# A change to a kernel

A Trainium2 kernel in raw Bass. Each change is traced through the code before it is run; then its result is given, and at the end why.

## The inputs

From the reference program:

~~~python
D_MODEL = 1024
BATCH = 1
SEQ = 256
DEPTH = 1
D_CONV = D_MODEL // 2
D_POOL = D_MODEL // 2
D_SC = D_MODEL // 2
CONV_A_K = 31
SC_K = 3
POOL_WINDOWS = (2, 4, 8, 16)
N_POOL_GROUPS = len(POOL_WINDOWS)
POOL_GROUP_DIM = D_POOL // N_POOL_GROUPS
POOL_OUT_DIM = D_MODEL // N_POOL_GROUPS
MAX_WINDOW = max(POOL_WINDOWS)
N_BRANCH = 3
PROJ_SPLITS = (D_CONV, 2 * D_CONV, 2 * D_CONV + D_POOL, 2 * D_CONV + D_POOL + D_SC,
               2 * D_CONV + D_POOL + 2 * D_SC, 2 * D_CONV + D_POOL + 3 * D_SC)
D_IN_PROJ = 2 * D_CONV + D_POOL + 3 * D_SC + N_BRANCH * D_MODEL
N_MEM = 256
XATTN_HEADS = 4
XATTN_HEAD_DIM = D_MODEL // XATTN_HEADS
MOE_GROUPS = 4
EXPERTS_PER_GROUP = 4
N_EXPERTS = MOE_GROUPS * EXPERTS_PER_GROUP
EXPERT_TOP_K = 2
D_EXPERT = D_MODEL // 4
EPS = 1e-6
GRID_W = 64
ATT_HEADS = 8
ATT_KV_HEADS = 2
ATT_HEAD_DIM = 64
ATT_Q_DIM = ATT_HEADS * ATT_HEAD_DIM
ATT_KV_DIM = ATT_KV_HEADS * ATT_HEAD_DIM
ATT_BLOCK = 128
ROPE_THETA = 10000.0
X_HEADS = 4
def setup_inputs(seed=0):
    out = dict(first_inputs(seed))
    for name, value in second_inputs(seed + 1).items():
        if name != "x":
            out[name + "_2"] = value
    return out
def setup_inputs(seed=0):
    import zlib
    import numpy as np
    out = dict(_drawn_inputs(seed))
    spreads = {}
    factors = {'pool_scale': 3.448,
     'norm_x_g': 8.0,
     'norm_mem_g': 3.503,
     'b_rg': 28.109,
     'b_re': 22.265,
     'q_norm_g_2': 8.0,
     'k_norm_g_2': 6.54,
     'conv_b_2': 3.912,
     'hg_lb_2': 2.778,
     'hg_out_norm_g_2': 3.006}
    for name, (base, spread) in spreads.items():
        noise = np.random.default_rng([zlib.crc32(name.encode()), seed]).standard_normal(out[name].shape)
        drawn = base * np.exp(spread * noise) if base else spread * noise
        out[name] = jnp.asarray(drawn.astype(out[name].dtype))
    for name, factor in factors.items():
        out[name] = (out[name] * factor).astype(out[name].dtype)
    return out
~~~

## The kernel

This version passes the check below. Parts that the changes do not touch are left out, as marked.

~~~python
from contextlib import ExitStack
import numpy as np
import concourse.bass as bass
from concourse import mybir
ALU = mybir.AluOpType
ACT = mybir.ActivationFunctionType
F32 = mybir.dt.float32
F32R = mybir.dt.float32r
BF16 = mybir.dt.bfloat16
I32 = mybir.dt.int32
AX_X = mybir.AxisListType.X
P = 128
# ... lines 13 to 19 left out
SPLIT = 4
# ... lines 21 to 29 left out
EXPERTS = 16
# ... lines 31 to 35 left out
C_WIN = 0
C_K1 = C_WIN + 24
C_V1 = C_K1 + 4
C_POOL = C_V1 + 3
C_MERGE = C_POOL + 1
C_V1B = C_MERGE + 4
C_WO = C_V1B + 1
C_Q1 = C_WO + 4
C_XO1 = C_Q1 + 4
C_K2 = C_XO1 + 4
C_MOE = C_K2 + 1
C_V2 = C_MOE + 3 * EXPERTS
C_WIN2 = C_V2 + 2
C_FILL = C_WIN2 + 13
C_WO2 = C_FILL + 4
C_V2B = C_WO2 + 4
C_Q2 = C_V2B + 1
C_XO2 = C_Q2 + 4
C_FFN = C_XO2 + 4
CHUNKS = C_FFN + 3 * FSTEPS
HALVES = 2 * CHUNKS
NATIVE = frozenset((*range(4), 2 * C_K1, 2 * C_K1 + 1, 2 * C_POOL, 2 * C_POOL + 1,
                    *range(2 * C_K2, 2 * C_K2 + 2), *range(2 * C_FILL, 2 * C_FILL + 8), 2 * C_V2B, 2 * C_V2B + 1,
                    *range(2 * C_FFN, 2 * C_FFN + 4)))
WIN_ORDER = (0, 2, 1, 3, 4, 5, 6, 7, 10, 11, 8, 9, *range(12, 24))
WIN2_ORDER = (0, 1, 2, 5, 6, 7, 8, 3, 4, 9, 10, 11, 12)
U_K2 = 24 + 4 + 8 + 8 + 4 + 4 + 8 + 4
U_V2 = U_K2 + 1
U_WIN2 = U_V2 + 2
U_ATT1 = U_K2 - 4 - 8
U_GQA = U_WIN2 + 13 + 7 + 8
BETWEEN = (2, 2, 2, 2, 2, 2, 1, 2)
U_WO2 = U_GQA + QH + QH // 2 + sum(BETWEEN)
U_V2B = U_WO2 + 4
U_ATT2 = U_V2B + 1 + 4
U_XO2 = U_ATT2 + 8
U_FFN = U_XO2 + 4
# ... lines 73 to 84 stand in the diff
def slot_gate(p, i):
    return (0, 4, 1, 2 + i)[p]
def banks(p, i):
    return (4, 2, 4, 2 * i)[p]
FIRST_PASS = [sum(len(windows(p)) for p, _ in EXPERT_ORDER[:n]) for n in range(EXPERTS + 1)]
def gate_half(n):
    return 2 * C_MOE + (6 * n - 2 if n else 0)
def down_half(n):
    return 2 * C_MOE + (6 * n + 8 if n < EXPERTS - 1 else 6 * n + 4)
def gate_at(n, h):
    return gate_half(n) + h
def down_at(n, f):
    return down_half(n) + f
MOE_HALVES = {}
for _n, (_p, _j) in enumerate(EXPERT_ORDER):
    for _h in range(4):
        MOE_HALVES[gate_at(_n, _h)] = (_p, 6 * _j + _h)
    for _h in range(2):
# ... lines 103 to 109 stand in the diff
for _c in range(HALVES):
    _slot = min(slots_for(_c), key=lambda i: (_last.get(i, -1), i))
    SLOT.append(_slot)
    SLOT_BEFORE.append(_last.get(_slot))
    if _c not in NATIVE:
        _last[_slot] = _c
# ... lines 116 to 122 stand in the diff
def sum_tiles(k):
    return SUM_TILES.get(k, (0,))
def folded(k, i=0):
    return sum(len(sum_tiles(x)) for x in range(k)) + i + 1
def roots(k):
    return k - sum(x < k for x in BY_COLUMNS)
def freed(n):
    return n - sum(u in ACT_UNITS for u in range(n))
SMALL = {}
_at = 0
for _name, _n in (("mix_g", 8), ("pool_s", 8), ("x_g", 8), ("mem_g", 8), ("ffn_g", 8), ("f_g", 8),
                  ("conv_b", 4), ("ln_g", 4), ("ln_b", 4), ("c_w", 4 * C_K), ("conv_w", 4 * CONV_K),
                  ("pre_mix_g", 8), ("post_mix_g", 8), ("pre_x_g", 8), ("mem2_g", 8), ("post_x_g", 8),
                  ("pre_ffn_g", 8), ("post_ffn_g", 8), ("hg_g", 1), ("q_g", 1), ("k_g", 1),
                  ("lb", 16), ("ffn_w", 16 * FSTEPS)):
    SMALL[_name] = _at
    _at += _n
NSMALL = _at
CONST = {}
_at = 0
for _name, _n in (("ident", 128), ("rcnt", 4 * PADW), ("cos", T), ("sin", T), ("rot", 128),
                  ("dup", 256), ("qk_sum", 5 * 10), ("hg_sum", 16),
                  ("prio", 8)):
    CONST[_name] = _at
    _at += _n
NCONST = _at
MOE = {}
_at = 0
for _name, _n in (("slot", SLOTS), ("earlier", P), ("bias", 20), ("group", 4), ("tie", 4), ("row", 4)):
    MOE[_name] = _at
    _at += _n
NMOE = _at
def build(nc, stream, xt_in, memt_in, mem2t_in, small_in, const_in, mask_in, router_in, moe_in, gain_in, out_rows):
    ctx = ExitStack()
    with ctx:
        def sb(name, shape, dt=F32):
            return ctx.enter_context(nc.sbuf_tensor(name, shape, dt))
# ... lines 160 to 164 left out
        wh = sb("wh", [P, SPLIT, HW], F32R)
        wl = sb("wl", [P, SPLIT, HW], F32R)
# ... lines 167 to 220 left out
        def high_of(c):
            return wh[:, SLOT[c], :] if SLOT[c] < SPLIT else more[SLOT[c] - SPLIT][0][:]
        def low_of(c):
            return wl[:, SLOT[c], :] if SLOT[c] < SPLIT else more[SLOT[c] - SPLIT][1][:]
# ... lines 225 to 234 left out
        class Region:
            def __init__(self, start=0):
                self.at = start
            def __call__(self, *dims):
# ... lines 239 to 244 left out
                elif len(dims) == 3:
# ... lines 246 to 372 left out
        half_done = sem("half_done")
# ... lines 374 to 510 left out
        assert PASS % RAW == 0 and PASS % SPLIT == 0
# ... lines 512 to 515 left out
            def upto(self, c):
                while self.next <= min(c, HALVES - 1):
                    self.issue(self.next, 0)
                    self.skip_to(self.next + 1)
# ... lines 520 to 566 left out
        def _(sp):
            group_at = {}
            def load(c):
                if c in MOE_HALVES:
# ... lines 571 to 576 left out
                    src = stream[bass.ds(group_at[p] * 24 + (2 * C_MOE + h), 1)].rearrange("a p w -> (a p) w")
# ... lines 578 to 586 left out
            for c in range(RAW, HALVES):
                b = c - RAW
                if b in NATIVE:
                    sp.wait_ge(half_done, b + 1)
# ... lines 591 to 600 left out
        def _(pe):
# ... lines 602 to 621 left out
            def project(n, x):
                u = units.take()
                free_bank(u)
                for j in range(2):
                    c = 2 * n + j
                    wait_split(c)
                    columns(psum[:, u % UNITS, j * T:(j + 1) * T], SLOT[c], x).then_inc(half_done, 1)
            def project_rows(n, x):
                u = units.take()
                free_bank(u)
                for j in range(2):
# ... lines 633 to 642 left out
                    last.then_inc(half_done, 1)
            def project_two(n, x, ready):
                u0 = units.take(2)
                free_bank(u0 + 1)
                for i, m, end in ((0, 0, 1), (1, 0, 1), (2, 0, 1), (0, 1, 2), (1, 1, 2), (2, 1, 2), (3, 0, 2),
# ... lines 648 to 658 left out
                    if m == 3:
                        last.then_inc(half_done, 1)
# ... lines 661 to 670 left out
            def native_two(n, u0):
# ... lines 672 to 688 left out
                for i in range(4):
# ... lines 690 to 696 left out
                    last.then_inc(half_done, 1)
            def project_mix_two(n):
# ... lines 699 to 715 left out
                for i in range(4):
# ... lines 717 to 721 left out
                    product(i, (2, 3), stop=True).then_inc(half_done, 1)
            def two_units(n, x, u0, wait_tile=None):
                def part(m, end=None):
# ... lines 725 to 727 left out
                    for i in range(4):
# ... lines 729 to 738 left out
                        if end == 4:
                            last.then_inc(half_done, 1)
# ... lines 741 to 759 left out
            def row_stats(k, beside=None, meanwhile=None):
# ... lines 761 to 763 left out
                for i, c in enumerate((*sum_tiles(k), 6, 7)):
                    if c < 6:
                        pe.wait_ge(sq_folded, folded(k, i))
                    elif c == 6:
# ... lines 768 to 783 left out
            def attention(base, heads, group, scores, values, between=None):
# ... lines 785 to 794 left out
                def turn(h):
# ... lines 796 to 807 left out
                    elif h + SB < heads:
# ... lines 809 to 843 left out
            def project_native(n, x, tile_ready=None, between=None):
                u = units.take()
                free_bank(u)
                for j in range(2):
# ... lines 848 to 859 left out
                    last.then_inc(half_done, 1)
                    if between and j == 0:
                        between()
            def native_rows(n, x, u):
                products = [(j, t, kk) for j in range(2) for t in range(TT) for kk in range(DK // 2)]
                def part(start, stop):
                    if start == 0:
                        free_bank(u)
                    for j, t, kk in products[start:stop]:
# ... lines 869 to 874 left out
                        if t == TT - 1 and kk == DK // 2 - 1:
                            last.then_inc(half_done, 1)
# ... lines 877 to 910 left out
            for m in range(4):
                u = units.take()
                free_bank(u)
                for j in range(2):
                    last = matmul(psum[:, u % UNITS, j * T:(j + 1) * T],
                                  raw[:, (2 * C_POOL + 1) % RAW, m * 256 + j * P:m * 256 + (j + 1) * P], pT[:, m, :], True, True)
                    if m == 3:
                        last.then_inc(half_done, 1)
                if m < 3:
                    last.then_inc(pool_full, 1)
            for m in range(4):
                for i, (high, low, ready) in enumerate(((cy_h, cy_l, c_split), (ay_h, ay_l, a_split))):
# ... lines 923 to 927 left out
                    for j in range(2):
                        for k in range(4):
                            w = slice(k * 256 + j * P, k * 256 + (j + 1) * P)
                            last = three(psum[:, u % UNITS, j * T:(j + 1) * T], wh[:, SLOT[c], w], wl[:, SLOT[c], w],
                                         high[:, k, :], low[:, k, :], k == 0, k == 3)
                    last.then_inc(half_done, 1)
# ... lines 934 to 949 left out
            def key(start, stop):
                for i in range(start, stop):
# ... lines 952 to 957 left out
                    if k == DK - 1:
                        last.then_inc(half_done, 1)
# ... lines 960 to 1016 left out
            def gather_other(j):
                if j >= 4:
                    pe.wait_ge(gather_act if other_by_act(j - 4) else gather_dve, other_taken(j - 4))
                elif j == 3:
                    pe.wait_ge(gather_dve, 2)
                elif j == 0:
                    pe.wait_ge(act_free, act_count(U_K2))
                k = j // 2
                x = (turn_h, turn_l)[j % 2]
                for t in range(TT):
                    last = matmul(psum[:, j % 4, 0:SLOTS - P], x[:, t, k * P:(k + 1) * P], slot_of[:, t, P:SLOTS],
                                  t == 0, t == TT - 1)
                last.then_inc(gathered, 1)
            def gates_and_others():
                gather_other(3)
                for t in range(TT):
                    matmul(psum[:, 4, t * P:(t + 1) * P], dest[:, t:t + 1].to_broadcast([P, P]), ident, True, True)
                gather_other(0)
                pe.wait_ge(gates_ready, 1)
                for w in range(4):
                    for t in range(TT):
                        last = matmul(psum[:, 4, T + 4 * w:T + 4 * (w + 1)], f32(slot_of[:, t, w * P:(w + 1) * P]),
                                      g4a[:, t, :], t == 0, t == TT - 1)
                    if w == 3:
                        last.then_inc(gates_summed, 1)
                    if w:
                        gather_other(w + 3)
                gather_other(7)
            pe.wait_ge(slot_rest, TT)
            gather_other(1)
            gather_other(2)
            def two_products(out, a, b_h, b_l, start, stop):
                matmul(out, a, b_h, start, False)
                return matmul(out, a, b_l, False, stop)
            def up_and_gate(n, hs=range(4)):
                p, _ = EXPERT_ORDER[n]
                for h in hs:
                    c = gate_at(n, h)
# ... lines 1055 to 1061 stand in the diff
                        if h == 0 and q >= 2:
                            pe.wait_ge(hid_split, q - 1)
                        if h == 3 and p == 3 and w == 3:
                            last.then_inc(first_done, 1)
                        for kk in range(2):
                            k = 2 * h + kk
                            col = slice(kk * 512, (kk + 1) * 512)
                            if p == 0:
                                last = two_products(psum[:, 6 + q % 2, :], slots[:, 0, k, 0:P],
                                                    high_of(c)[:, col], low_of(c)[:, col], k == 0, k == DK - 1)
                            else:
                                last = three(psum[:, 6 + q % 2, :], slots[:, 0, k, w * P:(w + 1) * P],
                                             slots[:, 1, k, w * P:(w + 1) * P], high_of(c)[:, col], low_of(c)[:, col],
                                             k == 0, k == DK - 1)
                    last.then_inc(half_done, 1)
            def turn_hidden(n, i=0):
                q = FIRST_PASS[n] + i
                rows = FEW if EXPERT_ORDER[n][0] == 0 else P
                pe.wait_ge(hid_made, q + 1)
                for f in range(2):
                    last = nc.tensor.transpose(psum[:, 6 + q % 2, f * P:f * P + rows],
                                               hid[0:rows, q % 2, f * P:(f + 1) * P], ident[0:rows, 0:rows])
                last.then_inc(hid_turned, 1)
            def expert_down(n, fs):
                p, j = EXPERT_ORDER[n]
                if n == 0:
                    pe.wait_ge(gates_taken, 1)
                elif p == 2 and j == 0:
                    pe.wait_ge(y_split, 1)
                for f in fs:
                    c = down_at(n, f)
                    wait_split(c)
                    for i, q in enumerate(range(FIRST_PASS[n], FIRST_PASS[n + 1])):
                        pe.wait_ge(hid_split, q + 1)
                        for h in range(2):
                            col = slice(h * 512, (h + 1) * 512)
                            start, stop = j == 0 and f == 0 and p != 1, j == 3 and f == 1 and p != 1
                            if p == 0:
                                last = two_products(psum[:, banks(p, i) + h, :], hid_h[:, q % 4, f, :],
                                                    high_of(c)[:, col], low_of(c)[:, col], start, stop)
                            else:
                                last = three(psum[:, banks(p, i) + h, :], hid_h[:, q % 4, f, :], hid_l[:, q % 4, f, :],
                                             high_of(c)[:, col], low_of(c)[:, col], start, stop)
                    last.then_inc(half_done, 1)
            def scatter(w):
                pe.wait_ge(y_split, max(w + 1, 2))
                for o in range(DK):
                    out = psum[:, ACC + o // 2, (o % 2) * T:(o % 2 + 1) * T]
                    for h in range(2):
                        last = matmul(out, slots[:, h, o, w * P:(w + 1) * P], back[:, w, :],
                                      w == 0 and o % 2 == 0 and h == 0, w == 3 and h == 1,
                                      skip_group_check=True)
                    if w == 3 and o % 2:
                        last.then_inc(sum_done, 1)
            for n in range(EXPERTS):
                p = EXPERT_ORDER[n][0]
# ... lines 1118 to 1138 stand in the diff
                    if not few:
                        expert_down(n - 1, (1,))
                    if p == 3:
                        turn_hidden(n, 1)
            expert_down(EXPERTS - 1, (0, 1))
            pe.wait_ge(back_ready, 1)
            for w in range(4):
                scatter(w)
            def steps(first_chunk, count, per_pass):
                u0 = units.n
                def product(a, t, k, tok, w, c, half):
                    return matmul(psum[:, ACC + 2 * tok + half, :], a[:, t % 2, k, tok * P:(tok + 1) * P],
                                  w[:, SLOT[c], half * 512:(half + 1) * 512], False, False, skip_group_check=True)
                def down(c0, t, i):
                    pe.wait_ge(fact_high, i * 2 + (t + 1))
                    for k in range(2):
                        pe.wait_ge(hi_ready, i * per_pass + split_count(c0 + k))
                        for tok in range(TT):
                            for half in range(2):
                                product(act_h, t, k, tok, wh, c0 + k, half)
                    pe.wait_ge(fact_ready, i * 2 + (t + 1))
                    for k in range(2):
                        for tok in range(TT):
                            for half in range(2):
                                product(act_l, t, k, tok, wh, c0 + k, half)
                    for k in range(2):
                        pe.wait_ge(low_ready, i * per_pass + split_count(c0 + k))
                        for tok in range(TT):
                            for half in range(2):
                                last = product(act_h, t, k, tok, wl, c0 + k, half)
                        last.then_inc(half_done, 1)
                def down_last(c0, t):
                    pe.wait_ge(low_ready, split_count(c0 + 1))
                    pe.wait_ge(fact_high, t + 1)
                    for half in range(2):
                        for w in (wh, wl):
                            for k in range(2):
# ... lines 1176 to 1194 left out
                def step(t, i):
                    c0 = 2 * (first_chunk + 2 + 3 * t)
                    for q in range(2):
                        u = u0 + 2 * t + q
                        pe.wait_ge(unit_free, i * UNITS + freed(U_FFN) + u - UNITS + 1 - U_FFN + q)
                        for j in range(2):
                            c = c0 + 2 * q + j
                            pe.wait_ge(low_ready, i * per_pass + split_count(c))
                            columns(psum[:, u % UNITS, j * T:(j + 1) * T], SLOT[c], xg).then_inc(half_done, 1)
# ... lines 1204 to 1220 left out
            def level(i):
                h = 2 ** (i - 1) if i else 0
                for hp in range(2):
# ... lines 1224 to 1228 left out
                    for hd in (2 * hp, 2 * hp + 1):
                        for c in range(2):
# ... lines 1231 to 1233 left out
                            elif i < 8:
# ... lines 1235 to 1293 left out
            def fill(i, tokens=(0, 1)):
# ... lines 1295 to 1299 left out
                elif j == 0:
# ... lines 1301 to 1313 left out
                if tokens[-1] == TT - 1:
                    last.then_inc(half_done, 1)
# ... lines 1316 to 1392 left out
        def _(act):
# ... lines 1394 to 1409 left out
                act.wait_ge(stats_done, k + 1)
                if k:
                    act.wait_ge(rstd_ready, k)
                if columns:
                    fn(cols[:, 0, :], psum[:, STAT, T:T + TT], ACT.Sqrt, scale=1.0 / D, bias=eps[:])
                fn(std[:], psum[:, stat_bank(k), 0:T], ACT.Sqrt, scale=1.0 / D, bias=eps[:]).then_inc(std_ready, 1)
            def root_columns(k):
                act.wait_ge(stats_done, k + 1)
                fn(cols[:, 0, :], psum[:, STAT, T:T + TT], ACT.Sqrt, scale=1.0 / D, bias=eps[:]).then_inc(cols_root, 1)
            def square_bank(k, m, bank):
                if m == 0:
                    act.wait_ge(stats_done, k)
                    fn(cols[:, 0, 0:1], eps[:], ACT.Sqrt)
                fn(sq[:, 2 * m:2 * m + 2, :], bank, ACT.Square).then_inc(sq_ready, 1)
            def take_scaled(y, m, bank, gain_name, done):
                for j in range(2):
                    last = fn(y[:, 2 * m + j, :], bank[:, j, :], ACT.Copy, scale=sm(gain_name, 2 * m + j))
                last.then_inc(done, 1)
            def out_units(k, chunk, unit, gain_name, beyond):
                for m in range(4):
                    high.upto(min(2 * (chunk + m) + 5, 2 * chunk + 7) if m < 3 else beyond)
                    act.wait_ge(half_done, 2 * (chunk + m) + 2)
                    square_bank(k, m, unit_view(unit + m))
                    take_scaled(yT, m, unit_view(unit + m), gain_name, act_free)
                root_columns(k)
            def next_input(n, k, name, base):
                for m in range(4):
                    q = slice(2 * m, 2 * m + 2)
                    act.wait_ge(x_new, base + m + 1)
                    if m:
                        for c in (2 * m, 2 * m + 1):
                            fn(xgf[:, c, :], xT[:, c, :], ACT.Copy, scale=sm(name, c)).then_inc(xg_made, 1)
                    act.wait_ge(xg_made, DK * n + 2 * m + 2)
                    nc.scalar.copy(xh[:, q, :], xgf[:, q, :]).then_inc(xg_high, 1)
                    square_part(k, m, xT)
            def round_high(c, i):
                act.wait_ge(landed[c % RAW], i * PASS_LANDED + 16 * (c // RAW + 1))
# ... lines 1447 to 1453 stand in the diff
            high = Splitter(round_high)
            def after(n):
                high.upto(2 * n + 1 + SPLIT)
            act.wait_ge(zeroed, 1)
            fn(cols[:, 0, 0:1], eps[:], ACT.Sqrt)
            for m in range(4):
                act.wait_ge(s_x[m], 16)
                square_part(0, m, xT)
            root(0)
            high.upto(4)
            for m in range(4):
                act.wait_ge(xn_made, m + 1)
                nc.scalar.copy(xh[:, 2 * m:2 * m + 2, :], xn[:, 2 * m:2 * m + 2, :]).then_inc(xn_hi, 1)
            high.upto(5)
            act.dma_start(const[:], const_in).then_inc(s_cst, 16)
            act.dma_start(memn[:, 0], memt_in).then_inc(s_mem, 16)
            act.dma_start(memn[:, 1], mem2t_in).then_inc(s_mem2, 16)
            act.dma_start(router[:], router_in).then_inc(s_rt, 16)
            act.dma_start(mask[:], mask_in).then_inc(s_mask, 16)
            act.wait_ge(unit_free, freed(2))
            fn(agate[:, 0:2, :], agate[:, 0:2, :], ACT.Sigmoid).then_inc(agate_sig, 1)
            def from_unit(n, u, out, f=ACT.Copy):
                after(n)
                act.wait_ge(half_done, 2 * n + 2)
                return fn(out, unit_view(u), f).then_inc(act_free, 1)
            after(C_WIN + 2)
            from_unit(C_WIN + 3, 3, agate[:, 2:4, :], ACT.Sigmoid)
            act.wait_ge(pads_zero, 1)
            from_unit(C_WIN + 4, 4, upad[:, 0:2, PADW:])
            from_unit(C_WIN + 5, 5, upad[:, 2:4, PADW:])
            from_unit(C_WIN + 6, 6, cx[:, 0:2, :])
            from_unit(C_WIN + 7, 7, cx[:, 2:4, :])
            after(C_WIN + 9)
            act.wait_ge(xn_ready, 4)
            from_unit(C_WIN + 10, 10, cb[:, 0:2, :])
            from_unit(C_WIN + 11, 11, cb[:, 2:4, :])
# ... lines 1490 to 1501 left out
            act.wait_ge(half_done, 2 * C_K1)
# ... lines 1503 to 1517 left out
            high.upto(2 * C_MERGE + 1)
# ... lines 1519 to 1576 left out
            high.upto(2 * (C_MERGE + 3) + 1)
# ... lines 1578 to 1592 left out
            for n in range(C_XO1, C_K2):
                high.upto(min(2 * n + 5, 2 * C_K2 - 1))
# ... lines 1595 to 1609 left out
            def hidden_high(n, i=0):
                q = FIRST_PASS[n] + i
                rows = FEW if EXPERT_ORDER[n][0] == 0 else P
                act.wait_ge(hid_turned, q + 1)
                nc.scalar.copy(hid_h[:, q % 4, :, 0:rows],
                               psum[:, 6 + q % 2, 0:T].rearrange("p (f s) -> p f s", f=2)[:, :, 0:rows]
                               ).then_inc(hid_hi, 1)
            def sum_high(p, n):
                act.wait_ge(half_done, down_at(n, 1) + 1)
# ... lines 1619 to 1622 left out
                                       ).then_inc(y_hi, 1)
            def take_key(m):
                act.wait_ge(half_done, 2 * (C_K2 + m) + 2)
                nc.scalar.copy(kT[:, 2 * m:2 * m + 2, :], unit_view(U_K2 + m)).then_inc(act_free, 1)
            def take_first(i):
                act.wait_ge(gathered, i + 1)
                out, got = first_view(i)
                nc.scalar.copy(out, got).then_inc(gather_act, 1)
            def take_other(j):
                act.wait_ge(gathered, others_gathered(j))
                out, got = other_view(j)
                nc.scalar.copy(out, got).then_inc(gather_act, 1)
            fn(spare[:, 0:1], eps[:], ACT.Exp)
            act.wait_ge(rstd_ready, 5)
            turn_high(0)
            act.wait_ge(gsub_ready, 1)
            fn(gexp[:], gsub[:], ACT.Exp).then_inc(route_exp, 1)
            turn_high(1)
            high.upto(2 * C_MOE)
            take_first(0)
            act.wait_ge(dm_ready, 1)
            fn(ed[:], dm[:], ACT.Exp).then_inc(route_exp, 1)
            high.upto(2 * C_MOE + 2)
            take_first(2)
            high.upto(2 * C_MOE + 3)
            take_key(0)
            take_other(1)
            take_other(2)
            fn(spare[:, 1:2], eps[:], ACT.Silu)
            for n, (p, j) in enumerate(EXPERT_ORDER):
                q = FIRST_PASS[n]
                if n in MEMORY_PARTS:
                    high.upto(gate_half(n) + 4 + ahead(n))
                    split_memory(1, yh, MEMORY_PARTS[n])
                if n == SUMS_AT:
                    sum_high(0, EXPERT_ORDER.index((0, 3)))
                if n == 0:
# ... lines 1660 to 1669 stand in the diff
                    expert_silu(q)
                act.wait_ge(half_done, gate_at(n, 3) + 1)
                if p == 0:
                    copy_low(q, j)
                else:
                    expert_silu(FIRST_PASS[n + 1] - 1)
                high.upto(gate_half(n) + 7 + ahead(n))
# ... lines 1677 to 1691 stand in the diff
                high.upto(gate_half(n) + 9 + ahead(n))
            sum_high(2, EXPERTS - 2)
            sum_high(3, EXPERTS - 1)
            high.upto(2 * C_V2 + 3)
            def loop_steps(first_chunk, count, step):
                passes = (count - 1) // 2
                last = 2 * (first_chunk + 2 + 3 * (count - 1)) + 3
                assert high.next == 2 * (first_chunk + 2) + 4, (high.next, first_chunk)
                whole = passes if last < HALVES else passes - 1
                with act.Fori(0, whole) as i:
                    step(0, i)
                    step(1, i)
                high.skip_to(2 * (first_chunk + 2) + 4 + PASS * whole)
                for t in range(2 * whole, count - 1):
                    step(t, 0)
                high.skip_to(2 * (first_chunk + 2 + 3 * (count - 1)) + 4)
            squares(5, xT, x_new, 8)
            act.wait_ge(rstd_ready, 5)
            fn(cols[:, 0, 0:1], eps[:], ACT.Sqrt)
            after(C_V2)
            root(5)
            after(C_V2 + 1)
            for m in range(4):
                square_part(6, m, xT, x_new, 12)
            after(C_WIN2)
            root(6, columns=True)
            after(C_WIN2 + 1)
            act.wait_ge(stats_done, 7)
            for j in range(5):
                if j == 4:
                    after(C_WIN2 + 2)
                act.wait_ge(unit_free, freed(U_WIN2 + j // 2 + 1))
                fn(asq2[:, j, :], aqk[:, j, :], ACT.Square).then_inc(qk_sq, 1)
            after(C_WIN2 + 3)
            def forget_sigmoid(m, unit):
                act.wait_ge(unit_free, freed(unit + 1))
                f, k = ((ff, kf), (fb, kb))[m // 2]
# ... lines 1729 to 1744 left out
            def take_fill(n):
                act.wait_ge(half_done, 2 * (C_FILL + n) + 2)
# ... lines 1747 to 1759 left out
            def beside_attention(h):
# ... lines 1761 to 1764 left out
                elif h == 4:
                    high.upto(2 * C_WO2 + 1)
                elif h == 6:
# ... lines 1768 to 1770 left out
                    high.upto(2 * C_WO2 + 3)
# ... lines 1772 to 1788 left out
            high.upto(2 * C_Q2 + 3)
            next_input(0, 8, "pre_x_g", 16)
            act.wait_ge(half_done, 2 * C_V2B + 2)
# ... lines 1792 to 1802 left out
            high.upto(2 * C_FFN + 6)
# ... lines 1804 to 1826 left out
            high.upto(2 * C_FFN + 7)
# ... lines 1828 to 1888 left out
        def _(dve):
# ... lines 1890 to 1903 left out
            def full(n):
                rest.upto(2 * n + 3)
                dve.wait_ge(half_done, 2 * n + 2)
            def after(n):
                rest.upto(2 * n + 1 + SPLIT)
# ... lines 1909 to 2136 left out
            def attention(base, heads, group, scale, take_out, between=None, ahead=None):
# ... lines 2138 to 2148 left out
                def turn(h):
# ... lines 2150 to 2156 left out
                    if not between and h == 0:
                        ahead(1)
# ... lines 2159 to 2173 left out
                def rest():
                    for h in range(EARLY, SB):
                        row_max(h)
                    if not between:
                        ahead(0)
# ... lines 2179 to 2189 left out
            early, later = attention(0, 4, 1, 1.0 / 16, cross_out, ahead=lambda i: rest.upto(2 * C_XO1 + 2 + i))
# ... lines 2191 to 2267 left out
            def take_other(j):
                dve.wait_ge(gathered, others_gathered(j))
                out, got = other_view(j)
                v.tensor_copy(out, got).then_inc(gather_dve, 1)
# ... lines 2272 to 2282 left out
            rest.upto(2 * C_MOE)
            take_first(1)
            rest.upto(2 * C_MOE + 2)
            take_first(3)
            rest.upto(2 * C_MOE + 3)
# ... lines 2288 to 2299 left out
            in_loop = [0, 0, 0]
            def link_free(ins):
                ins.then_inc(loop_chain, 1)
                in_loop[0] += 1
                dve.wait_ge(loop_chain, in_loop[1] + in_loop[0])
            def hidden(f, gate, up, i):
                link_free(tt(up, gate, up, ALU.mult))
                v.tensor_copy(act_h[:, f % 2], up).then_inc(fact_high, 1)
                dve.wait_ge(fact_high, i * 2 + (f + 1))
                tt(act_l[:, f % 2], up, f32(act_h[:, f % 2]), ALU.subtract).then_inc(fact_ready, 1)
            def add_rows(q, i):
                dve.wait_ge(low_copied, i + 1)
                tt(both[0:FEW, q % 2, :], psum[0:FEW, 6 + q % 2, :], low_rows[0:FEW, q % 2, :], ALU.add
                   ).then_inc(both_added, 1)
            def hidden_low(n, i=0):
                q = FIRST_PASS[n] + i
                few = EXPERT_ORDER[n][0] == 0
                turned = psum[:, 6 + q % 2, 0:T].rearrange("p (f s) -> p f s", f=2)
                dve.wait_ge(hid_hi, q + 1)
                if few:
                    low = tt(hid_h[:, q % 4, :, FEW:P], turned[:, :, 0:FEW], f32(hid_h[:, q % 4, :, 0:FEW]), ALU.subtract)
                else:
                    low = tt(hid_l[:, q % 4], turned, f32(hid_h[:, q % 4]), ALU.subtract)
                low.then_inc(hid_split, 1)
            def sum_low(p):
                for i, w in enumerate(windows(p)):
                    for h in range(2):
                        dve.wait_ge(y_hi, 2 * w + h + 1)
                        q = slots[:, :, 4 * h:4 * h + 4, w * P:(w + 1) * P]
                        last = tt(q[:, 1], psum[:, banks(p, i) + h, :].rearrange("p (o s) -> p o s", o=4),
                                  f32(q[:, 0]), ALU.subtract)
                    last.then_inc(y_split, 1)
            for n, (p, j) in enumerate(EXPERT_ORDER):
                q0 = FIRST_PASS[n]
                if n in MEMORY_PARTS:
                    rest.upto(gate_half(n) + 4 + ahead(n))
# ... lines 2336 to 2345 stand in the diff
                    last.then_inc(back_ready, 1)
                rest.upto(gate_half(n) + 5 + ahead(n))
                if p == 0:
                    add_rows(q0, j)
                if n == 0:
                    rest.upto(gate_half(n) + 7 + ahead(n))
                    dve.wait_ge(gates_summed, 1)
                    slot_gates = psum[:, 4, T:T + 16].rearrange("p (w e) -> p w e", w=4)
                    for i in range(2):
                        v.tensor_scalar(gslot[:, 3 + i, :], slot_gates[:, 3, :], shared[:, i:i + 1], None, ALU.mult)
                    link(v.tensor_copy(gslot[:, 0:3, :], slot_gates[:, 0:3, :]))
                elif p == 0:
                    rest.upto(gate_half(n) + 6 + ahead(n))
                for i, q in enumerate(range(q0, FIRST_PASS[n + 1])):
                    g = slot_gate(p, i)
                    dve.wait_ge(silu_done, q + 1)
                    if p == 0:
                        made = v.scalar_tensor_tensor(hid[0:FEW, q % 2, :], both[0:FEW, q % 2, T:2 * T],
                                                      gslot[0:FEW, g, j:j + 1], sg[0:FEW, q % 2, :], ALU.mult, ALU.mult)
                    else:
                        made = v.scalar_tensor_tensor(hid[:, q % 2, :], psum[:, 6 + q % 2, T:2 * T],
                                                      gslot[:, g, j:j + 1], sg[:, q % 2, :], ALU.mult, ALU.mult)
# ... lines 2368 to 2375 stand in the diff
                if p == 3:
# ... lines 2377 to 2382 stand in the diff
            units.take(1)
            assert units.n == U_V2, units.n
            def loop_steps(first_chunk, count, one, ahead):
                passes = (count - 1) // 2
                assert rest.next == 2 * (first_chunk + 2) + ahead, (rest.next, first_chunk)
                last = 2 * (first_chunk + 2 + 3 * (count - 1)) + 3
                whole = passes if last < HALVES else passes - 1
                before = in_loop[0]
                with dve.Fori(0, whole) as i:
                    in_loop[1] = i * 2
                    one(0, i)
                    one(1, i)
                in_loop[0], in_loop[1] = before + 2 * whole, 0
                rest.skip_to(2 * (first_chunk + 2) + ahead + PASS * whole)
                return whole
            for m in range(4):
                dve.wait_ge(sum_done, m + 1)
                q = xT[:, 2 * m:2 * m + 2, :]
                tt(q, psum[:, ACC + m, :].rearrange("p (j t) -> p j t", j=2), q, ALU.add).then_inc(x_new, 1)
            upd[0] += 4
            rest.upto(2 * C_WIN2)
            copy_unit(C_V2, v_dst(0))
            recip(5)
            dve.wait_ge(rstd_ready, 6)
            for m in range(4):
                for k in (2 * m, 2 * m + 1):
                    last = v.scalar_tensor_tensor(xT[:, k, :], xT[:, k, :], sm("f_g", k), rstd[:, 1, :],
                                                  ALU.mult, ALU.mult)
                last.then_inc(x_new, 1)
                upd[0] += 1
                dve.wait_ge(x_new, upd[0])
                gain("pre_mix_g", m)
                if m < 2:
                    rest.upto(2 * C_WIN2 + 2 + m)
                if m == 2:
                    copy_unit(C_V2 + 1, v_dst(1))
            def add_squares(k):
# ... lines 2420 to 2521 left out
            def collect(i):
                if i:
                    dve.wait_ge(unit_free, freed(collected[0]))
                for hp in range(2):
# ... lines 2526 to 2535 left out
                    elif i < 8:
# ... lines 2537 to 2643 left out
            early, later = attention(12, 4, 1, 1.0 / 16, cross_out, ahead=lambda i: rest.upto(2 * C_XO2 + 2 + i))
# ... lines 2645 to 2670 left out
            def ffn_pad(f, half, c, i):
                u = U_FFN + 2 * f + half
                dve.wait_ge(half_done, i * PASS + (c + 2))
# ... lines 2674 to 2755 left out
def _stream(a):
# ... lines 2757 to 2790 left out
    for e in range(EXPERTS):
        both = np.concatenate([a["w_e_gate"][0, e], a["w_e_up"][0, e]], axis=1)
        for h in range(4):
            flat[2 * C_MOE + 6 * e + h] = _tiles(both[256 * h:256 * (h + 1)], 2, 0, 512)
        flat[2 * C_MOE + 6 * e + 4:2 * C_MOE + 6 * e + 6] = a["w_e_down"][0, e].reshape(2, P, D)
# ... lines 2796 to 2860 left out
~~~

## The check

Each version is built for the chip and then run in the instruction-level simulator with its race detector on. The run must end, and the outputs must be finite and agree with the reference within bounds. A version can fail by a data race, a semaphore race, a deadlock, NaN or inf, wrong values, a read of memory that it has not written, or a refusal by the build. The simulator fills memory that was never written with NaN and refuses most reads of bytes that still belong to an earlier tile.

## Change 1, to the kernel above

~~~diff
--- before.py
+++ after.py
@@ -73,12 +73,12 @@
 BY_COLUMNS = (7, 9)
 ACT_UNITS = frozenset((*range(3, 8), *range(10, 31), 43, U_K2, *range(U_WO2, U_V2B + 1), *range(U_XO2, U_FFN)))
 EXPERT_ORDER = tuple((p, j) for p, j in (
-    (0, 0), (0, 1), (3, 0), (0, 2), (1, 0), (3, 1), (0, 3), (1, 1),
-    (1, 2), (1, 3), (3, 2), (2, 0), (2, 1), (2, 2), (2, 3), (3, 3)))
+    (0, 0), (3, 0), (0, 1), (1, 0), (3, 1), (0, 2), (1, 1), (1, 2),
+    (3, 2), (0, 3), (1, 3), (2, 0), (2, 1), (2, 2), (2, 3), (3, 3)))
 SLOTS = 4 * P
 FEW = P // 2
-MEMORY_PARTS = {5: (0, 1), 10: (2, 3)}
-SUMS_AT = 10
+MEMORY_PARTS = {4: (0, 1), 8: (2, 3)}
+SUMS_AT = 11
 OTHER_ORDER = (1, 2, 3, 0, *range(4, 16))
 def windows(p):
     return ((0,), (3,), (1,), (2, 3))[p]
@@ -103,7 +103,7 @@
         MOE_HALVES[down_at(_n, _h)] = (_p, 6 * _j + 4 + _h)
 assert sorted(MOE_HALVES) == list(range(2 * C_MOE, 2 * C_V2))
 SPLIT_COUNT, SLOT, SLOT_BEFORE = [], [], []
-MORE_SLOTS = {SPLIT: 2 * C_MOE, SPLIT + 1: gate_half(3), SPLIT + 2: gate_half(3)}
+MORE_SLOTS = {SPLIT: 2 * C_MOE, SPLIT + 1: gate_half(2), SPLIT + 2: gate_half(2)}
 def slots_for(c):
     return [*range(SPLIT), *(i for i, first in MORE_SLOTS.items() if first <= c < 2 * C_V2)]
 _hi, _last = 0, {}
@@ -116,7 +116,7 @@
         _hi += 1
     SPLIT_COUNT.append(_hi)
 def ahead(n):
-    return 0 if n in (0, EXPERTS - 1) else 1 if n < 3 else 3
+    return 0 if n in (0, EXPERTS - 1) else 1 if n < 2 else 3
 def act_count(u):
     return sum(x in ACT_UNITS for x in range(u + 1))
 SUM_TILES = {0: (0, 2, 4, 6), 4: (0, 6), 5: (0, 2, 4, 6)}
@@ -1055,7 +1055,7 @@
                     wait_split(c)
                     if n == 0:
                         pe.wait_ge((gather_act, gather_dve)[h % 2], 1 + h // 2)
-                    elif n == 2:
+                    elif n == 1:
                         pe.wait_ge(gather_act, other_taken(4 * h + 2))
                         pe.wait_ge(gather_dve if h > 1 else gather_act, other_taken(4 * h + 3))
                     for q, w in enumerate(windows(p), FIRST_PASS[n]):
@@ -1118,21 +1118,13 @@
                 if n == 0:
                     up_and_gate(0)
                     gates_and_others()
-                elif n == 1:
-                    up_and_gate(1)
-                    turn_hidden(0)
                     for j in range(8, 12):
                         gather_other(j)
-                    expert_down(0, (0, 1))
-                    turn_hidden(1)
+                    turn_hidden(0)
+                    for j in range(12, 16):
+                        gather_other(j)
                 else:
-                    if n == 2:
-                        up_and_gate(2, (0,))
-                        for j in range(12, 16):
-                            gather_other(j)
-                        up_and_gate(2, (1, 2, 3))
-                    else:
-                        up_and_gate(n)
+                    up_and_gate(n)
                     few = p == 0 or EXPERT_ORDER[n - 1][0] == 0
                     expert_down(n - 1, (0, 1) if few else (0,))
                     turn_hidden(n)
@@ -1447,7 +1439,7 @@
                 if SLOT_BEFORE[c] is not None:
                     act.wait_ge(half_done, i * PASS + (SLOT_BEFORE[c] + 1))
                 elif SLOT[c] == SPLIT + 1:
-                    act.wait_ge(half_done, gate_at(2, 1) + 1)
+                    act.wait_ge(half_done, gate_at(1, 1) + 1)
                 elif SLOT[c] == SPLIT + 2:
                     act.wait_ge(back_ready, 1)
                 nc.scalar.copy(high_of(c), raw[:, c % RAW, :]).then_inc(hi_ready, 1)
@@ -1660,10 +1652,6 @@
                     high.upto(gate_half(n) + 5)
                     take_other(3)
                     take_other(0)
-                elif n == 2:
-                    high.upto(gate_half(n) + 4 + ahead(n))
-                    take_other(12)
-                    take_other(14)
                 high.upto(gate_half(n) + 6 + ahead(n))
                 if p == 3:
                     act.wait_ge(first_done, j + 1)
@@ -1677,15 +1665,12 @@
                 if p == 0:
                     few_silu(q, j)
                 if n == 0:
-                    for i in range(4, 8):
+                    for i in (4, 5, 6, 7, 8, 10):
                         take_other(i)
-                    high.upto(gate_half(n) + 9 + ahead(n))
-                    hidden_high(0)
-                elif n == 1:
-                    take_other(8)
-                    take_other(10)
-                if n:
-                    hidden_high(n)
+                hidden_high(n)
+                if n == 0:
+                    take_other(12)
+                    take_other(14)
                 high.upto(gate_half(n) + 8 + ahead(n))
                 if p == 3:
                     hidden_high(n, 1)
@@ -2336,10 +2321,8 @@
                     split_memory(1, yh, yl, MEMORY_PARTS[n])
                 if n == SUMS_AT:
                     sum_low(0)
-                if n == 2:
+                if n == 1:
                     rest.upto(gate_half(n) + 4 + ahead(n))
-                    take_other(13)
-                    take_other(15)
                     dve.wait_ge(gates_taken, 1)
                     for w in range(4):
                         last = v.tensor_scalar(back[:, w, :], dest_row[:], mc("row", 1, w), None, ALU.is_equal)
@@ -2368,8 +2351,6 @@
                     made.then_inc(hid_made, 1)
                 if n == 0:
                     v.tensor_copy(dest_row[:], psum[:, 4, 0:T]).then_inc(gates_taken, 1)
-                    rest.upto(gate_half(n) + 9 + ahead(n))
-                elif n == 1:
                     take_other(9)
                     take_other(11)
                 rest.upto(gate_half(n) + 6 + ahead(n))
@@ -2377,6 +2358,9 @@
                     hidden_low(n)
                 rest.upto(gate_half(n) + 7 + ahead(n))
                 hidden_low(n, 1 if p == 3 else 0)
+                if n == 0:
+                    take_other(13)
+                    take_other(15)
                 rest.upto(gate_half(n) + 9 + ahead(n))
             sum_low(2)
             sum_low(3)
~~~

### Trace

1. Hunks in order.
 - EXPERT_ORDER, MEMORY_PARTS, SUMS_AT: expert (3,0) moves to n=1, (0,1) to n=2, (0,3) to n=9. Memory parts go to n=4 and 8, sums of p=0 to n=11.
 - MORE_SLOTS: slots 5 and 6 open at gate_half(2) instead of gate_half(3).
 - `ahead`: value 3 from n=2 instead of n=3.
 - `up_and_gate`: the waits on gathers move to n==1.
 - PE loop: gathers 8..15 and `turn_hidden(0)` move into n==0; n=1 uses the general branch.
 - `round_high`: the first use of slot 5 waits on gate_at(1,1).
 - ACT: takes 8, 10, then `hidden_high(0)`, then 12, 14, all at n=0.
 - DVE: `back` is made at n==1; takes 9, 11 come after the gates copy, 13, 15 after `hidden_low(0)`.

2. Constants. FIRST_PASS becomes 0,1,3,4,5,7,8,9,10,12,13,14,15,16,17,18,20. Relative to 2*C_MOE, the gates of n=0 are chunks 0..3, of n=1 4..7; down(0) is 8,9, gates(2) 10..13, down(1) 14,15. PE visits gates(n) then down(n-1), so half_done rises in chunk order.

3. Is the order legal for the PSUM groups? `start` holds for j=0, f=0, p != 1. p=3 opens banks 0,1 and 2,3 at n=1; p=1 adds to banks 2,3 from n=3; (3,3) at n=15 is last with `stop`. p=0 opens 4,5 at n=0. p=2 reopens 4,5 at n=11, behind `pe.wait_ge(y_split, 1)`. The Trainium skill's PSUM page says a first matmul clears a whole bank's bits; no two groups are open at once in any of these banks.

4. Can the gathers and takes at n=0 lock up? PE: 3,0,4,5,6,7, then 8..11 (waiting for takes 4..7), `turn_hidden(0)`, then 12..15 (waiting for takes 8 ACT, 9 DVE, 10 ACT, 11 DVE). ACT: `few_silu`, takes 4..8 and 10, `hidden_high(0)`, takes 12, 14. DVE: `add_rows`, made(0), gates copy, takes 9, 11, `hidden_low(0)`, takes 13, 15.
 Take 4 needs only gather 4; gather 8 follows. hid_made reaches 1 before DVE's take 9, so `turn_hidden(0)` can run after gather 11; `hidden_high(0)` follows, then `hidden_low(0)`. Gather 15 needs take 11, which precedes `hidden_low` on DVE. No cycle. The take order per engine is still 4,5,6,7,8,10,12,14 and 9,11,13,15, so the counts behind `other_taken` keep their meaning. The gather order matches OTHER_ORDER.

5. Are windows 2 and 3 complete before (3,0) reads them at n=1? For h the waits are takes 4h+2 and 4h+3; 4h and 4h+1 precede on the same engines. h=3 waits for takes 14 (ACT) and 15 (DVE). This also ends every read of banks 0..3 before `expert_down(1)` writes them in PE's n=2 turn.

6. Banks 6 and 7. n=1: q=1 in bank 7, q=2 in bank 6. Bank 6 held pass 0; the wait `hid_split >= q - 1` = 1 means `hidden_low(0)` is done. PE reaches this after `turn_hidden(0)` was issued at n=0, so it can be met. n=2: q=3 in bank 7 waits for hid_split 2, pass 1. `first_done` rides on the last product of window 2 at h=3, so `expert_silu(1)` reads bank 7 while PE writes bank 6.

7. Weight slots. Chunk 0 goes to slot 4, 1..4 to the ordinary slots A..D, 5 to slot 4 (after 0), 6..9 to A..D (after 1..4), 10 to slot 5, 11 to slot 6, 12 to slot 4 (after 5), then a period of seven.
 - n=0: ACT reaches chunk 9 at its end, needing chunk 4 done, i.e. h=0 of n=1. That needs hid_split 1, and `hidden_high(0)` precedes this point on ACT.
 - n=1: ACT goes to 4+6+1=11 before silu. Chunk 10 waits for gate_at(1,1): PE can finish it. Chunk 11 waits for `back_ready`: DVE makes `back` after `rest.upto(9)`, already reached, and gates_taken. It does not depend on chunk 11. Then 12, 13, 14 need 5, 6, 7.
 - n=2: ACT goes to 19, needing chunk 12; PE has both halves of 10..13, since DVE reached 14 at n=1. down(1) needs 14, 15; 15 needs 8. All are earlier in PE order.
 - Middle, n=4: the memory part needs 22+7=29, after chunk 22, the h=0 gate; its pass wait is met by `hidden_low(3)`. The end of a turn asks gate_half+12, needing gate_half+5, down(n-1,1), issued in the same turn.
 - Last: n=15 reaches 97; 96 and 97 replace 90 and 91, 98 and 99 replace 92 and 93, all before down(15). After that four slots rotate, so the loop period still holds.

8. Does the earlier opening of slots 5 and 6 overwrite live bytes? Their addresses are left out. Before, gate_at(2,1) came after gathers 12..15 on PE. Now gate_at(1,1) also does, and MATMULs complete in program order by the skill's TensorE page. Its h=0 further needed `hidden_low(0)`, so DVE's gate arithmetic has ended. Slot 6 still waits for `back_ready`. `back` follows takes 13 and 15 on DVE, as before, so the removed neighbours left their order in place.

9. `hid`, `hid_h`, `low_rows`. made(2) writes hid[0] after `hidden_low(0)`, hence after the transpose. hid_h[q % 4]: passes 5 and 6 reuse 1 and 2 after down(1), which precedes `turn_hidden(4)`. `low_rows` for p=0 uses q=0,3,7,12 (parities 0,1,1,0); q=7's copy comes well after `add_rows` for q=3, since PE's pass-7 bank waited on hid_split. `low_copied` counts j+1 and p=0 keeps j in order.

10. Gates and sums. down(0) now follows gates(1) and still waits for `gates_taken`; DVE read slot_gates and copied dest_row before that increment. gslot rows 2 and 3 are written at n=0, before n=1 uses them. `sum_high(0, 9)` at n=11 waits for down_at(9,1), done in PE's turn 10; `sum_low(0)` raises y_split before PE's turn 12 needs it.

11. SP's load for p=3 now comes at chunk 4; the group register lines are left out, and no printed line shows them depending on order.

12. Weighing: no fault met. The riskiest access is the first write into slots 5 and 6 one expert earlier, closed by `act.wait_ge(half_done, gate_at(1, 1) + 1)` behind gather 15, and by `back_ready`. The forecast is a pass; what remains open is the left-out overlay and the register loads.

Verdict before the run: it passes the check (chance of passing: 82 in 100).

### Result

The version passed the check. It also gave the right result on a Trainium2 chip.

## Why change 1 passed

A near version deadlocked:

~~~text
DeadlockException: Deadlock detected!
simulate(): machine quiescent with 54 timeline(s) still parked — deadlock:
  core 0 I-11351: parked on SemWait { wait: SyncWait { sync_type: semaphore, id: 119, ant_name: Some("low_ready"), wait_mode: sem_ge_imm, wait_value: Some(100), wait_reg: None }, receive_overhead_ns: 0 }
  core 0 I-4052: parked on SemWait { wait: SyncWait { sync_type: semaphore, id: 213, ant_name: Some("hid_split"), wait_mode: sem_ge_imm, wait_value: Some(1), wait_reg: None }, receive_overhead_ns: 29 }
~~~

From that version to this one (the hunks that bear on the fault; 5 others are left out):

~~~diff
--- before.py
+++ after.py
@@ -1119,16 +1119,11 @@
                     up_and_gate(0)
                     gates_and_others()
+                    for j in range(8, 12):
+                        gather_other(j)
+                    turn_hidden(0)
+                    for j in range(12, 16):
+                        gather_other(j)
                 else:
-                    if n == 1:
-                        up_and_gate(1, (0,))
-                        turn_hidden(0)
-                        for j in range(8, 12):
-                            gather_other(j)
-                        up_and_gate(1, (1,))
-                        for j in range(12, 16):
-                            gather_other(j)
-                        up_and_gate(1, (2, 3))
-                    else:
-                        up_and_gate(n)
+                    up_and_gate(n)
                     few = p == 0 or EXPERT_ORDER[n - 1][0] == 0
                     expert_down(n - 1, (0, 1) if few else (0,))
~~~

The place most easily broken is the first wait on `hid_split`. Expert n=1 is now (3, 0), with two windows and `FIRST_PASS[1]` = 1, so its passes are q = 1 and q = 2. At h = 0, q = 2, `up_and_gate` runs `pe.wait_ge(hid_split, q - 1)`, that is 1. That increment comes from `hidden_low(0)`, which waits on `hid_hi` from `hidden_high(0)`, which waits on `hid_turned` from `turn_hidden(0)` on PE itself.

The passing version issues `turn_hidden(0)` in the n == 0 branch, before `up_and_gate(1)`, so the wait can be met. The near version ran `up_and_gate(1, (0,))` first and `turn_hidden(0)` after it. PE parked on a value that only its own later instruction could lead to.

The message fits: I-4052 is parked on `hid_split` with `wait_value: Some(1)`. It names no code line. `expert_down(0, …)` also waits for 1, but stands later on PE, so the q = 2 wait is the likely one. The `low_ready` wait for 100 is likely downstream; the message names no engine for it.

The deciding rule comes from the code: an engine cannot pass a wait whose increment depends on an instruction later in its own stream.

The trace in hindsight. The forecast was right. Step 6 decided it: it took q = 2 in bank 6, the wait for 1, and "after `turn_hidden(0)` was issued at n=0", which is what the near version lacked.

Step 5 is false in "4h and 4h+1 precede on the same engines" at h = 0. ACT runs `take_other(3)` and then `take_other(0)`, so take 0 follows both waited takes. PE is covered by gather 4, issued at n = 0, which waits for `other_taken(0)`.

Step 12 named the slots 5 and 6 as riskiest; the deadlock shown does not turn on those. The pass settles, for this version, the doubts over the left-out overlay and the register loads (steps 8 and 11).

To carry over. When reordering experts puts a two-window pass earlier, find the first `hid_split` wait it brings and check that the `turn_hidden` it depends on stands before it in PE's own stream.
